# A change to a kernel

A Trainium2 kernel in raw Bass. Each change is traced through the code before it is run; then its result is given, and at the end why.

## The inputs

From the reference program:

~~~python
D_MODEL = 1024
BATCH = 1
SEQ = 512
DEPTH = 2
CTX_LEN = 256
GRID_W = 64
HEAD_DIM = 64
N_HEADS_A = 8
N_KV_A = 2
N_HEADS_B = 8
N_KV_B = 2
WINDOW = 128
BLOCK = 128
D_FF = -(-8 * D_MODEL // (3 * 256)) * 256
ROPE_THETA = 10000.0
NORM_EPS = 1e-6
NEG_INF = -1e30
Q_A = N_HEADS_A * HEAD_DIM
KV_A = N_KV_A * HEAD_DIM
Q_B = N_HEADS_B * HEAD_DIM
KV_B = N_KV_B * HEAD_DIM
IN_SIZES = (Q_A, KV_A, KV_A, Q_B, KV_B, KV_B, D_MODEL, D_MODEL)
IN_COLS = Q_A + 2 * KV_A + Q_B + 2 * KV_B + 2 * D_MODEL
ROPE_BASE = 10000.0
RW_HEADS = 4
RW_HEAD_DIM = 64
RW_DIM = RW_HEADS * RW_HEAD_DIM
RW_DECAY_RANK = 32
RW_A_RANK = 32
RW_V_RANK = 32
RW_GATE_RANK = 64
RW_GN_EPS = 64e-5
RW_IN = 3 * RW_DIM + RW_DECAY_RANK + RW_A_RANK + RW_GATE_RANK
RET_HEADS = 4
RET_HEAD_DIM = 64
RET_DIM = RET_HEADS * RET_HEAD_DIM
RET_CHUNK = 128
RET_IN = 4 * RET_DIM
MLA_HEADS = 8
MLA_NOPE = 64
MLA_ROPE = 32
MLA_V = 64
MLA_Q_RANK = 384
MLA_KV_RANK = 256
MLA_DIM = MLA_HEADS * MLA_V
ATTN_BLOCK = 128
def setup_inputs(seed=0):
    out = dict(first_inputs(seed))
    for name, value in second_inputs(seed + 1).items():
        if name != "x":
            out[name + "_2"] = value
    return out
def setup_inputs(seed=0):
    import zlib
    import numpy as np
    out = dict(_drawn_inputs(seed))
    spreads = {}
    factors = {'b_ada': 2.802,
     'norm1_g': 8.0,
     'norm2_g': 4.044,
     'q_norm_g': 8.0,
     'k_norm_g': 8.0,
     'sink_a': 8.0,
     'rw_w2_2': 3.706,
     'rw_a0_2': 3.879,
     'rw_k_k_2': 3.875,
     'rw_gn_w_2': 2.873,
     'rw_gn_b_2': 8.0,
     'rw_v0_2': 200.0,
     'mla_q_norm_2': 7.486,
     'mla_kv_norm_2': 4.463,
     'rw_v1_2': 8.0,
     'rw_v2_2': 8.0}
    for name, (base, spread) in spreads.items():
        noise = np.random.default_rng([zlib.crc32(name.encode()), seed]).standard_normal(out[name].shape)
        drawn = base * np.exp(spread * noise) if base else spread * noise
        out[name] = jnp.asarray(drawn.astype(out[name].dtype))
    for name, factor in factors.items():
        out[name] = (out[name] * factor).astype(out[name].dtype)
    return out
~~~

## The kernel

This version passes the check below. Parts that the changes do not touch are left out, as marked.

~~~python
from contextlib import ExitStack
import numpy as np
import concourse.bass as bass
from concourse import mybir
F32 = mybir.dt.float32
F32R = mybir.dt.float32r
I32 = mybir.dt.int32
ALU = mybir.AluOpType
ACT = mybir.ActivationFunctionType
AX_X = mybir.AxisListType.X
P = 128
D = 1024
KD = D // P
S = 512
C = 256
T = S + C
DEPTH = 2
HD = 64
# ... lines 19 to 25 left out
BANK = 512
UNIT = 1024
RING = 4
SPLIT = 2
ADA_COLS = 256
MOD_COLS = 56
Z_KA, Z_VA, Z_KB, Z_VB, Z_QA, Z_QB, Z_GA, Z_GB = 0, 1, 2, 3, 4, 8, 12, 20
# ... lines 33 to 37 left out
CHUNK = 64
# ... lines 39 to 59 left out
    at = 0
# ... lines 61 to 89 left out
        keys, queries = pair_order(2), order[pair_order(8)]
# ... lines 91 to 94 left out
        out.append(np.stack([gate, up], axis=1).reshape(-1, P, UNIT))
# ... lines 96 to 106 left out
        for part in range(2):
# ... lines 108 to 111 left out
        out.append(np.stack([gate, up], axis=1).reshape(-1, P, UNIT))
# ... lines 113 to 119 left out
    parts = {"final1": columns(a["final_norm_g"]), "final2": columns(a["final_norm_2"])}
# ... lines 121 to 146 left out
    before = i[:, None] < i[None, :]
# ... lines 148 to 155 left out
    before, after = np.where(i[None, :] >= i[:, None], 0.0, NEG), np.where(i[None, :] <= i[:, None], 0.0, NEG)
# ... lines 157 to 166 left out
    row, to = (i % CHUNK)[:, None], np.arange(CHUNK)[None, :]
# ... lines 168 to 186 left out
    at, where, rows = 0, {}, []
# ... lines 188 to 191 left out
    return np.ascontiguousarray(np.concatenate(rows, axis=1)), where
class Count:
    def __init__(self, sem):
        self.sem, self.base = sem, 0
    def at(self, n):
        return self.base + n
class Chain:
    def __init__(self, sem):
        self.sem, self.base, self.step, self.loop = sem, 0, 0, None
    def link(self, engine, ins):
        self.step += 1
        ins.then_inc(self.sem, 1)
        value = self.base + self.step
        engine.wait_ge(self.sem, value if self.loop is None else self.loop + value)
    def enter(self, i, per):
        self.base, self.step = self.base + self.step, 0
# ... lines 208 to 210 left out
        self.base, self.step, self.loop = self.base + times * self.per, 0, None
class Gemm:
    def __init__(self, tiles, body, units, parts, segs):
        self.tiles, self.body, self.units, self.parts, self.segs = tiles, body, units, parts, segs
        self.turns = (tiles - 2) // body if (tiles - 2) // body >= 2 else 0
def build(nc, dram, where, where1, where2, where3, n_units):
    with ExitStack() as ctx:
        counts = []
        def count(name):
            counts.append(Count(ctx.enter_context(nc.semaphore(name))))
            return counts[-1]
# ... lines 222 to 224 left out
        def at(name, shape, offset=None, dt=F32):
            if offset is None:
                offset = place["end"]
                place["end"] += -(-4 * int(np.prod(shape[1:])) // 32) * 32
            return nc.alloc_sbuf_tensor_at(name, shape, dt, offset=offset, align_bytes=32), offset
        ring, _ = at("ring", [P, RING, UNIT])
        xL, _ = at("xL", [P, KD, S])
        xC, _ = at("xC", [P, KD, C])
        hL, h_at = at("hL", [P, KD, S])
        hC, _ = at("hC", [P, KD, C])
        low, _ = at("low", [P, KD * T], h_at, F32R)
        high, high_at = at("high", [P, KD * T], None, F32R)
        arena, arena_at = at("arena", [P, Z_TILES * T])
        arena_r, _ = at("arena_r", [P, Z_TILES * T], arena_at, F32R)
        small, _ = at("small", [P, sum(n for _, n in where.values())])
        const, _ = at("const", [P, sum(n for _, n in where1.values())])
        mod, _ = at("mod", [P, MOD_COLS, 2])
        gain, _ = at("gain", [P, 2, KD, 2])
        eps, _ = at("eps", [P, 2])
        stat, _ = at("stat", [P, 32])
        neg_sink, _ = at("neg_sink", [P, 8])
        keep, _ = at("keep", [P, SHIFTED])
        decay_end, _ = at("decay_end", [P, 2, S // CHUNK])
        tmp, _ = at("tmp", [P, 2, T])
        work, work_at = at("work", [P, 2, T])
        rstd, _ = at("rstd", [P, 2, T])
        vtok, _ = at("vtok", [P, T // P, 2 * P])
        w_high, _ = at("w_high", [P, SPLIT, UNIT], work_at, F32R)
# ... lines 253 to 258 left out
        high_f, _ = at("high_f", [P, KD * T], high_at)
        low_f, _ = at("low_f", [P, KD * T], h_at)
        inv_rms, _ = at("inv_rms", [P, S], cond_at)
        const3, _ = at("const3", [P, sum(n for _, n in where3.values())], cond_at + 4 * S)
        inverses, _ = at("inverses", [P, 4, 2, 4, CHUNK], scan_at)
        related, _ = at("related", [P, 4, 4, CHUNK], scan_at + 8192)
        end_mix, _ = at("end_mix", [P, 4, 4, 2, CHUNK], scan_at + 12288)
        states, _ = at("states", [P, S // CHUNK, 2, CHUNK], scan_at + 20480)
        early, _ = at("early", [P, 4, 4, CHUNK], h_at)
        reads, _ = at("reads", [P, 4, 4, CHUNK], h_at + 4096)
        start_mix, _ = at("start_mix", [P, 4, 4, 2, CHUNK], h_at + 8192)
        ps = ctx.enter_context(nc.psum_tensor("ps", [P, 8 * BANK], F32))
# ... lines 271 to 290 left out
        chain_v, chain_s, chain_g = chain("chain_v"), chain("chain_s"), chain("chain_g")
# ... lines 292 to 298 left out
        def con(name):
            at, n = where1[name]
            return const[:, at:at + n]
        def bank(n, w=BANK):
# ... lines 303 to 325 left out
        def split_unit(act, dve, v, c, i, turns, w_high=w_high, w_low=w_low, SPLIT=SPLIT):
            slot, place = (stream["split"] + c) % SPLIT, (stream["used"] + c) % RING
            if act:
                wait_unit(act, stream["used"] + c, turns, i)
                if i is not None or stream["split"] + c >= SPLIT:
                    act.wait_ge(split_used.sem, v + (stream["split"] + 1 - SPLIT))
                act.activation(w_high[:, slot, :], ring[:, place, :], ACT.Copy).then_inc(unit_high.sem, 1)
            if dve:
                dve.wait_ge(unit_high.sem, v + (stream["split"] + 1))
                dve.tensor_tensor(w_low[:, slot, :], ring[:, place, :], w_high[:, slot, :].bitcast(F32),
                                  ALU.subtract).then_inc(unit_free.sem, 1)
# ... lines 337 to 343 left out
        def gemm_tensor(pe, g, inner=(), late=None):
# ... lines 345 to 365 left out
            def beside(t):
# ... lines 367 to 431 left out
        def split_hidden(where_to):
            first = KF * T
            out = []
            if where_to == "both":
                after = 6
                for k in range(KF):
                    if k < after:
                        hi = arena_r[:, first + k * T:first + (k + 1) * T]
                    else:
                        half, n = divmod(k - after, 8)
                        hi = (high, low)[half][:, n * T:(n + 1) * T]
# ... lines 443 to 457 left out
        class Modulation:
# ... lines 459 to 504 left out
            def finish_columns(self, dve, groups, sets):
                c0, n = 2 * self.block0, 2 * self.blocks
                for s in range(2):
                    for h in range(2):
                        got = groups[:, 32 * h:32 * h + n].rearrange("p (b s) -> p b s", s=2)[:, :, s]
                        out = mod[:, c0:c0 + n, s].rearrange("p (b h) -> p b h", h=2)[:, :, h]
                        bias = col(f"b_ada{self.l}", c0, n).rearrange("p (b h) -> p b h", h=2)[:, :, h]
# ... lines 512 to 552 left out
        class Rows:
# ... lines 554 to 582 left out
            def vector_parts(self, dve, t):
                for m in self.by_tile.get(t, ()):
                    n, s = self.steps[m]
                    _, to, both = self.jobs[n]
# ... lines 587 to 622 left out
        with nc.Block() as block:
            @block.sync
            def _(sync):
                sync.dma_start(small[:, :], dram["small"]).then_inc(params_in.sem, 16)
                sync.dma_start(const[:, :], dram["const1"]).then_inc(params_in.sem, 16)
                sync.dma_start(cond[:, :, :], dram["cond"]).then_inc(params_in.sem, 16)
                sync.dma_start(xL[:, :, :], dram["x"]).then_inc(tokens_in.sem, 16)
                sync.dma_start(xC[:, :, :], dram["ctx"]).then_inc(tokens_in.sem, 16)
                first_mod.sync(sync)
                load_units(sync, RING)
                sync.wait_ge(params_in.sem, 48)
            @block.tensor
            def _(pe):
                pe.wait_ge(left_s.sem, 1)
                for t in range(first_mod.hooks):
                    if t == 1:
                        pe.wait_ge(squares_sum.sem, KD - 1)
                        for b, at, w in ((5, 0, S), (6, S, C)):
                            mm = pe.matmul(bank(b, w), con("mean_all"), tmp[:, 1, at:at + w], start=True, stop=True)
                        mm.then_inc(pe_ready.sem, 1)
                    first_mod.tensor_parts(pe, t)
# ... lines 644 to 665 left out
            def _(act):
# ... lines 667 to 674 left out
                act.activation(tmp[:, 0, :], ps[:, 5 * BANK:5 * BANK + T], ACT.Abs_reciprocal_sqrt,
                               bias=eps[:, 0:1]).then_inc(act_ready.sem, 1)
# ... lines 677 to 680 left out
        left_v.base, left_s.base, params_in.base = 2, 1, 48
        squares_in.base, squares_sum.base, pe_ready.base, act_ready.base = KD, KD - 1, 1, 1
        def stream_segs(both):
            return [(0, S, xL)] + ([(S, C, xC)] if both else [])
        def last_norm(gain_of):
            with nc.Block() as block:
                @block.tensor
                def _(pe):
                    mean_of_squares(pe, [(0, 0, S)])
                @block.scalar
                def _(act):
                    act.wait_ge(pe_ready.sem, pe_ready.at(1))
                    act.activation(rstd[:, 0, 0:S], bank(0), ACT.Abs_reciprocal_sqrt, bias=eps[:, 0:1]).then_inc(act_ready.sem, 1)
                @block.vector
                def _(dve):
                    dve.wait_ge(act_ready.sem, act_ready.at(1))
                    inverse_root(dve, rstd[:, 0, 0:S], bank(0), EPS, rstd[:, 1, 0:S])
                    for k in range(KD):
                        dve.scalar_tensor_tensor(xL[:, k, :], xL[:, k, :], gain_of(k), rstd[:, 0, 0:S], ALU.mult,
                                                 ALU.mult).then_inc(vec_ready.sem, 1)
                @block.sync
                def _(sync):
                    for k in range(0, KD, 2):
                        sync.wait_ge(vec_ready.sem, vec_ready.at(k + 2))
                        sync.dma_start(dram["out"][:, k:k + 2, :], xL[:, k:k + 2, :]).then_inc(out_sent.sem, 16)
                    sync.wait_ge(out_sent.sem, 16 * KD // 2)
        class Norm:
# ... lines 708 to 723 left out
            def scalar(self, act, gemms, first):
                act.wait_ge(pe_ready.sem, pe_ready.at(1))
                act.activation(tmp[:, 0, 0:self.total], self.mean, ACT.Abs_reciprocal_sqrt,
                               bias=eps[:, 0:1]).then_inc(act_ready.sem, 1)
# ... lines 728 to 806 left out
        class LateNorm:
# ... lines 808 to 812 left out
            def high(self, act, k, own):
                act.activation(self.halves(k)[0], xL[:, k, :], ACT.Copy, scale=self.gain_of(k)).then_inc(high_ready.sem, 1)
            def low(self, dve, k, own):
                hi, lo = self.halves(k)
                dve.wait_ge(high_ready.sem, high_ready.at(own + k + 1))
                dve.scalar_tensor_tensor(lo, xL[:, k, :], self.gain_of(k), hi.bitcast(F32), ALU.mult,
                                         ALU.subtract).then_inc(low_ready.sem, 1)
            def squares(self, act, t):
# ... lines 821 to 823 left out
                for n, scale in enumerate((1.0, self.twice(t))):
# ... lines 825 to 828 left out
                    act.activation(dst, xL[:, t, :], ACT.Square, scale=scale).then_inc(squares_in.sem, 1)
# ... lines 830 to 839 left out
            def tensor(self, pe):
# ... lines 841 to 845 left out
                pe.matmul(bank(7), con("mean_all"), inv_rms[:, :], start=True, stop=True).then_inc(pe_ready.sem, 1)
            def scalar(self, act):
                if self.twice:
                    act.wait_ge(vec_ready.sem, vec_ready.at(1))
                    act.activation(inv_rms[:, :], bank(7), ACT.Abs_reciprocal_sqrt).then_inc(act_ready.sem, 1)
                    act.activation(first_root[:, :], bank(6), ACT.Abs_reciprocal_sqrt, bias=eps[:, 0:1]).then_inc(act_ready.sem, 1)
                else:
                    act.wait_ge(pe_ready.sem, pe_ready.at(1))
                    act.activation(inv_rms[:, :], bank(7), ACT.Abs_reciprocal_sqrt, bias=eps[:, 0:1]).then_inc(act_ready.sem, 1)
# ... lines 855 to 1005 left out
                def _(sync):
                    run(sync, "sync", stages, saved)
                @block.tensor
                def _(pe):
                    run(pe, "tensor", stages, saved)
                @block.vector
                def _(dve):
                    run(dve, "vector", stages, saved)
                @block.scalar
                def _(act):
                    run(act, "scalar", stages, saved)
                @block.gpsimd
                def _(pool):
                    run(pool, "gpsimd", stages, saved)
# ... lines 1020 to 1031 left out
        class ToZ(Evict):
# ... lines 1033 to 1036 left out
            def scalar(self, act, g, t, c):
                if g.on_scalar:
                    wait_tile(act, g, t)
                    act.activation(z[:, bass.ds(t + g.z0, 1), S:T].rearrange("p a t -> p (a t)"),
                                   bank(4 * (c % 2) + 1, C), ACT.Copy).then_inc(left_s.sem, 1)
# ... lines 1042 to 1052 left out
        class Heads:
# ... lines 1054 to 1057 left out
            values = {3: (Z_VA, 2), 5: (Z_VB, 2)}
# ... lines 1059 to 1076 left out
                        mm = pe.transpose(ps[:, b * BANK + n * P:b * BANK + n * P + P], z[:, tile, n * P:n * P + P], con("ident"))
# ... lines 1078 to 1091 left out
            def scalar_parts(self, act, t):
                if t - 1 in self.values:
                    tile, b = self.values[t - 1]
                    act.wait_ge(values_turned.sem, values_turned.at(1 + (tile == Z_VB)))
                    act.activation(z[:, tile, :], ps[:, b * BANK:b * BANK + T], ACT.Copy).then_inc(values_out.sem, 1)
# ... lines 1097 to 1103 left out
                if t - 2 in self.normed:
# ... lines 1105 to 1109 left out
                    act.activation(self.root[:, 0:w], ps[:, self.SUM * BANK:self.SUM * BANK + w], ACT.Abs_reciprocal_sqrt,
                                   bias=eps[:, 0:1]).then_inc(root_out.sem, 1)
            def vector_parts(self, dve, t):
# ... lines 1113 to 1131 left out
                if t in self.turned:
                    m, tile = self.of_turn.index(t), self.turned[t]
                    if tile in self.normed.values():
                        dve.wait_ge(normed_out.sem, normed_out.at(list(self.normed.values()).index(tile) + 1))
# ... lines 1136 to 1145 left out
            def gpsimd(self, pool):
                for m, tile in enumerate(self.turned.values()):
                    x = z[:, tile, 0:S]
                    pool.wait_ge(turn_sin.sem, turn_sin.at(m + 1))
                    chain_g.link(pool, pool.tensor_tensor(x, x, con("cos1"), ALU.mult))
                    pool.tensor_tensor(x, x, tmp[:, m % 2, 0:S], ALU.add).then_inc(turn_out.sem, 1)
            def finish(self):
                for c, n in ((values_turned, 2), (values_out, 2), (sq_out, 5), (mean_in, 5), (mean_read, 5), (root_out, 5), (normed_out, 5),
                             (turn_sin, 10), (turn_out, 10)):
                    c.base += n
        scores_in, max_out, exp_out, probs_out = (count(n) for n in ("scores_in", "max_out", "exp_out", "probs_out"))
# ... lines 1157 to 1163 stand in the diff
                return e * 1024 + (i % 2 * BANK if pairs[i]["keys"] <= BANK else 0)
            def clear_of(i):
                if i and (pairs[i]["keys"] > BANK or pairs[i - 1]["keys"] > BANK):
                    return i
                return max(0, i - 1)
            def sinks(i):
                return sum(pair["sink"] is not None for pair in pairs[:i])
            def begun(i):
                def count(i):
                    small = [pair["keys"] <= BANK for pair in pairs[i:i + 2]]
                    return min(n, i + 1 + (small == [True, True]))
# ... lines 1175 to 1177 left out
            with nc.Block() as block:
                @block.sync
                def _(sync):
                    for part in beside:
                        part.sync_parts(sync)
                @block.tensor
                def _(pe):
                    def scores(i):
                        pair = pairs[i]
                        for e in range(2):
                            if clear_of(i):
                                pe.wait_ge(exp_out.sem, exp_out.at(2 * (clear_of(i) - 1) + e + 1))
                            if pair["wide"] or e:
                                for c in range(len(pair["scores"][0])):
                                    for f in ((e,) if pair["wide"] else (0, 1)):
                                        q, k, at, w = pair["scores"][f][c]
                                        to = scores_at(i, f) + at
                                        mm = pe.matmul(ps[:, to:to + w], q, k, start=True, stop=True)
                                if pair["wide"]:
                                    mm.then_inc(scores_in.sem, 1)
                        if not pair["wide"]:
                            mm.then_inc(scores_in.sem, 2)
                    def turn(j):
                        pair = pairs[j]
                        tiles = pair["keys"] // P
                        for e in range(2):
                            pe.wait_ge(probs_out.sem, probs_out.at(2 * j + e + 1))
                            if j:
                                pe.wait_ge(turned_out.sem, turned_out.at(2 * j))
                            for m in range(tiles):
                                to = turned_at(j, e) + m * P
                                mm = pe.transpose(ps[:, to:to + P], probs[:, j % 3, e, m * P:m * P + P], con("ident"))
                            mm.then_inc(turned_in.sem, 1)
                    def values(j):
                        pair = pairs[j]
                        pe.wait_ge(turned_out.sem, turned_out.at(2 * j + 2))
                        if beside:
                            pe.wait_ge(heads_out.sem, heads_out.at(j + 1))
                        elif j:
                            pe.wait_ge(heads_copied.sem, heads_copied.at(j))
                        tiles = pair["keys"] // P
# ... lines 1219 to 1223 left out
                        mm.then_inc(heads_in.sem, 1)
# ... lines 1225 to 1236 left out
                def _(dve):
                    def maxima(i):
                        pair = pairs[i]
                        st, keys = stat[:, 8 * (i % 4):8 * (i % 4) + 8], pair["keys"]
                        for e in range(2):
                            dve.wait_ge(scores_in.sem, scores_in.at(2 * i + e + 1))
# ... lines 1243 to 1248 left out
                            if pair["sink"] is not None:
                                dve.tensor_scalar(st[:, 2 + e:3 + e], st[:, e:e + 1], -scale, pair["sink"][e][1],
                                                  ALU.mult, ALU.min).then_inc(max_out.sem, 1)
                            else:
                                dve.tensor_scalar(st[:, 2 + e:3 + e], st[:, e:e + 1], -scale, None,
                                                  ALU.mult).then_inc(max_out.sem, 1)
                    def normalize(j):
                        pair, st = pairs[j], stat[:, 8 * (j % 4):8 * (j % 4) + 8]
                        dve.wait_ge(exp_out.sem, exp_out.at(2 * j + 2))
                        if pair["sink"] is not None:
                            dve.wait_ge(sinks_out.sem, sinks_out.at(sinks(j + 1)))
                            chain_v.link(dve, dve.tensor_tensor(st[:, 4:6], st[:, 4:6], st[:, 6:8], ALU.add))
                        chain_v.link(dve, dve.reciprocal(st[:, 4:6], st[:, 4:6]))
# ... lines 1262 to 1275 stand in the diff
                        for m in begun(i):
                            maxima(m)
                        for part in beside:
                            part.vector_parts(dve, i)
                @block.scalar
                def _(act):
                    def copy(j, e):
                        keys = pairs[j]["keys"]
                        act.wait_ge(turned_in.sem, turned_in.at(2 * j + 2))
                        act.activation(probs[:, j % 3, e, 0:keys], ps[:, turned_at(j, e):turned_at(j, e) + keys],
                                       ACT.Copy).then_inc(turned_out.sem, 1)
                    def exponent(i, e):
                        pair, st = pairs[i], stat[:, 8 * (i % 4):8 * (i % 4) + 8]
                        keys = pair["keys"]
                        act.wait_ge(max_out.sem, max_out.at(2 * i + e + 1))
                        if i >= 3:
                            act.wait_ge(heads_in.sem, heads_in.at(i - 2))
                        act.activation(probs[:, i % 3, e, 0:keys], ps[:, scores_at(i, e):scores_at(i, e) + keys],
                                       ACT.Exp, bias=st[:, 2 + e:3 + e], scale=scale,
                                       accum_out=st[:, 4 + e:5 + e]).then_inc(exp_out.sem, 1)
                    def sink(i):
                        pair, st = pairs[i], stat[:, 8 * (i % 4):8 * (i % 4) + 8]
                        for e in range(2):
                            ins = act.activation(st[:, 6 + e:7 + e], pair["sink"][e][0], ACT.Exp, bias=st[:, 2 + e:3 + e])
                        ins.then_inc(sinks_out.sem, 1)
                    def heads(j):
                        act.wait_ge(heads_in.sem, heads_in.at(j + 1))
                        return act.activation(pairs[j]["y"], ps[:, O_AT:O_AT + P], ACT.Copy)
                    def clear():
                        return act.activation(ps[:, O_AT:O_AT + P], con("ident"), ACT.Copy, scale=0.0)
                    if beside:
                        clear().then_inc(heads_out.sem, 1)
                    for i in range(n + 2):
                        if i < n:
                            exponent(i, 0)
                            exponent(i, 1)
                            if pairs[i]["sink"] is not None:
                                sink(i)
                        if i == n:
                            split_unit(act, None, 0, 0, None, 0)
# ... lines 1316 to 1324 stand in the diff
                                part.scalar_parts(act, i)
                            if beside:
                                act.wait_ge(heads_copied.sem, heads_copied.at(i - 1))
                                clear().then_inc(heads_out.sem, 1)
                            if i == n:
                                split_unit(act, None, 1, 1, None, 0)
                @block.gpsimd
                def _(pool):
                    def split(y, hi, lo):
                        chain_g.link(pool, pool.tensor_copy(hi, y))
                        pool.tensor_tensor(lo, y, hi.bitcast(F32), ALU.subtract)
                    for parts in more:
                        split(*parts)
                    for j, pair in enumerate(pairs):
                        pool.wait_ge(heads_copied.sem, heads_copied.at(j + 1))
                        split(pair["y"], *pair["halves"])
            for part in beside:
                part.finish()
            heads_copied.base += n
            heads_out.base += bool(beside)
            sinks_out.base += sinks(n)
# ... lines 1346 to 1351 stand in the diff
            ctx_tiles = [S // P, S // P + 1]
            def v_of(branch, e, tiles):
                return [z[:, (Z_VA, Z_VB)[branch], m * P + e * HD:m * P + e * HD + HD] for m in tiles]
            for pair in range(4):
                sink = [(col(f"sink{l}", pair + 4 * e), neg_sink[:, pair + 4 * e:pair + 4 * e + 1]) for e in range(2)]
                for n in range(S // P):
# ... lines 1358 to 1360 left out
                    scores = [[(z[r, Z_QA + pair, n * P:n * P + P], z[r, Z_KA, near[0] * P:near[0] * P + w], 0, w),
                               (z[r, Z_QA + pair, n * P:n * P + P], z[r, Z_KA, S:T], w, C)] +
                              [(z[r, Z_QA + pair, n * P:n * P + P], z[r, Z_KA, m * P:m * P + P], w + C, P) for m in after]
                              for r in halves]
                    keys = w + C + len(after) * P
                    first = 0 if n else P
# ... lines 1367 to 1374 stand in the diff
                for n in range(C // P if l == 0 else 0):
                    for branch, (zq, zk) in enumerate(((Z_QA, Z_KA), (Z_QB, Z_KB))):
                        own.append({"scores": [[(z[r, zq + pair, S + n * P:S + n * P + P], z[r, zk, S:T], 0, C)] for r in halves],
                                    "mask": None, "keys": C, "wide": False, "sink": sink if branch == 0 else None,
                                    "y": hC[:, 4 * branch + pair, n * P:n * P + P],
                                    "halves": (z_r[:, zq + pair, S + n * P:S + n * P + P],
                                               loC[:, 4 * branch + pair, n * P:n * P + P]),
                                    "values": [v_of(branch, e, ctx_tiles) for e in range(2)]})
            return pairs + own
# ... lines 1384 to 1524 left out
        def gemm(tiles, body, units, parts, segs, split, on_scalar=False):
# ... lines 1526 to 1528 left out
        def mlp(both, gate, normed, halves, after, beside=None, later=None, also=()):
# ... lines 1530 to 1589 left out
        def place_at(first, n=1):
            return arena[:, first:first + n * UNIT]
        cond0 = place_at(Z_GB * T + 5 * T - 2 * UNIT, 2)
        rows0 = Rows(row_jobs[:3 * KD],
                     {1: 2, 2: 2, 3: 4, 4: 4, 5: 2, 6: 4, 7: 2, 8: 4, 9: 1, 10: 3, 11: 2, 12: 3, 13: 1, 14: 4, 15: 1, 16: 3, 17: 4, 18: 2},
                     cond0, [place_at(Z_GB * T + 5 * T - 4 * UNIT + n * UNIT) for n in range(2)], ps[:, 6 * BANK:8 * BANK], 1,
                     [(19, 0, 2 * KD, 3 * KD, 2 * KD, 2, 1)], True, 18)
# ... lines 1597 to 1603 stand in the diff
                                          ([(None, z_r[:, Z_QA + k, S:T], loC[:, k, :])] if both else []) for k in range(KD)])
            out = gemm(KD, 4, 1, K8, segments(both), [sums.halves(k, both) for k in range(KD)])
            out.z0 = 0
            merge.z0 = 0
            cond1, cond2 = place_at(0, 2), place_at(KF * T - 2 * UNIT, 2)
            rows1 = Rows(row_jobs[3 * KD:] + later[:4], {t: 3 for t in range(KD)}, cond1,
# ... lines 1610 to 1627 left out
        def flat(m):
            return m.rearrange("p a t -> p (a t)")
# ... lines 1630 to 1633 left out
        W_L, W_LW, W_A, W_G, W_KK, W_KP = (pair_array(n) for n in range(6))
# ... lines 1635 to 1639 left out
        class Prepare(Evict):
# ... lines 1641 to 1647 left out
            def scalar(self, act, g, t, c):
                if t < SHIFTED:
# ... lines 1650 to 1652 left out
                    act.activation(tmp[:, t % 2, 1:S + 1], z2[:, t, :], ACT.Copy,
                                   scale=col(f"mu{self.l}", t)).then_inc(mixed.sem, 1)
# ... lines 1655 to 1704 left out
            def scalar_parts(self, act, t):
# ... lines 1706 to 1721 left out
                elif t == 5:
# ... lines 1723 to 1726 left out
                    if l > 0:
                        act.wait_ge(v_rank.sem, v_rank.at(1))
                        act.activation(self.rank_v, ps[0:RW_V, 1 * BANK:2 * BANK], ACT.Copy).then_inc(v_in.sem, 1)
# ... lines 1730 to 1740 left out
                elif t in (14, 15, 17, 18):
                    n = (14, 15, 17, 18).index(t)
                    dst, scale = ((t0, 1.0), (t1, 1.0), (t0, -1.0), (t1, 1.0))[n]
                    act.wait_ge(expo_in.sem, expo_in.at(n + 1))
                    act.activation(dst, dst if n in (0, 3) else W_L, ACT.Exp, scale=scale).then_inc(expo_out.sem, 1)
            def tables(self, tile):
                return (cos_mla, sin_mla) if tile == Z2_KR else (cos_ret, sin_ret)
            def turn(self, dve, t):
                m, tile = list(self.turned).index(t), self.turned[t]
                dve.wait_ge(left_v.sem, left_v.at(tile + 1))
                if m >= 2:
                    dve.wait_ge(turn_out.sem, turn_out.at(m - 1))
                for q in range(4):
                    here, there = slice(32 * q, 32 * q + 32), slice(32 * (q ^ 1), 32 * (q ^ 1) + 32)
                    ins = dve.tensor_tensor(tmp[there, m % 2, 0:S], z2[here, tile, :], self.tables(tile)[1][here, :], ALU.mult)
                ins.then_inc(turn_sin.sem, 1)
# ... lines 1757 to 1762 left out
            def vector_parts(self, dve, t):
# ... lines 1764 to 1810 left out
                elif t == 13:
                    dve.tensor_tensor(t0, W_L, W_LW, ALU.subtract).then_inc(expo_in.sem, 2)
# ... lines 1813 to 1819 left out
                elif t == 16:
# ... lines 1821 to 1824 left out
                    for n in range(2):
                        by_chunk = W_L[:, n, :].rearrange("p (c t) -> p c t", t=CHUNK)
                        end = by_chunk[:, :, CHUNK - 1:CHUNK].to_broadcast([P, S // CHUNK, CHUNK])
# ... lines 1828 to 1855 left out
        class Latents:
# ... lines 1857 to 1876 left out
            def root(self, act, m):
# ... lines 1878 to 1880 left out
                act.activation(self.places(m)[2], bank(self.BANK_AT), ACT.Abs_reciprocal_sqrt, bias=eps[:, 0:1],
                               scale=D / (P * self.groups[m][1])).then_inc(lat_root.sem, 1)
# ... lines 1883 to 1902 left out
        def rwkv_scan(l):
# ... lines 1904 to 1916 left out
            end = whole(W_KP).rearrange("p (q j t) -> p q j t", j=2, t=CHUNK)
            by_chunk = W_L.rearrange("p j (n c t) -> p c n j t", n=tiles, c=2)
            chunks = 2 * tiles
            PRODUCTS, TOKENS, PARTS, LEVELS, EARLY, READS = (2, 4, 6), 0, 2, 4, 6, 0
            SOLVED, STEPS, CHAIN_AT = (7, 7, 7, 2), (6, 6, 4, 2), 6 * BANK + 384
            def mask(name, times=4):
# ... lines 1923 to 1935 left out
            with nc.Block() as block:
# ... lines 1937 to 2098 left out
                def _(pool):
                    for n in range(tiles):
                        pool.wait_ge(mats_out.sem, mats_out.at(3 * n + 1))
                        every = inverses[:, n].rearrange("p k h t -> p (k h) t")
                        pool.tensor_tensor(every, every, mask("eye", 8), ALU.add).then_inc(eye_out.sem, 1)
# ... lines 2104 to 2234 left out
        def mixers(l):
# ... lines 2236 to 2268 left out
            with nc.Block() as block:
                @block.sync
                def _(sync):
                    load_units(sync, u0 + 5 + RING)
                @block.tensor
                def _(pe):
# ... lines 2275 to 2311 left out
                    def turn(src, b):
                        for n in range(tiles):
                            for j in range(2):
                                at = b * BANK + (2 * n + j) * P
                                mm = pe.transpose(ps[:, at:at + P], src[:, j, n * P:n * P + P], con("ident"))
                        mm.then_inc(ret_tok.sem, 1)
                    def scores(half):
                        for n in (2 * half, 2 * half + 1):
                            for j in range(2):
                                for e in range(2):
                                    at = (SCORES[half] + e) * BANK + (2 * (n % 2) + j) * P
                                    mm = pe.matmul(ps[:, at:at + P], K[halves[e], j, n * P:n * P + P],
                                                   Q[halves[e], j, n * P:n * P + P], start=True, stop=True)
                        mm.then_inc(ret_s.sem, 1)
# ... lines 2326 to 2381 left out
                def _(pool):
                    late = lambda m: m[:, :, P:S].rearrange("p j (n t) -> p j n t", t=P)
                    decay = con2("q_decay").rearrange("p (j t) -> p j t", j=2).unsqueeze(2).to_broadcast([P, 2, tiles - 1, P])
                    def queries_cos(m):
                        wait_up(pool, ROTATE[m])
                        pool.tensor_tensor(rope_x[:, m, :], rope_x[:, m, :], cos_mla, ALU.mult).then_inc(rope_cos.sem, 1)
                    pool.tensor_tensor(late(q_late), late(Q), decay, ALU.mult).then_inc(ret_q.sem, 1)
                    queries_cos(0)
                    queries_cos(1)
                @block.scalar
                def _(act):
# ... lines 2393 to 2395 left out
                    def shared(e):
# ... lines 2397 to 2525 left out
        def second_projection(l, normed, beside=None):
# ... lines 2527 to 2553 left out
    parts = constants2()
# ... lines 2555 to 2580 left out
~~~

## The check

Each version is built for the chip and then run in the instruction-level simulator with its race detector on. The run must end, and the outputs must be finite and agree with the reference within bounds. A version can fail by a data race, a semaphore race, a deadlock, NaN or inf, wrong values, a read of memory that it has not written, or a refusal by the build. The simulator fills memory that was never written with NaN and refuses most reads of bytes that still belong to an earlier tile. The race detector takes semaphore waits and drains, with what follows from them, as order. Queue order serves between TensorE's matmuls and transposes, except in the row-tile case below; on another engine it does not order a compute instruction's write after an earlier compute instruction's read, whatever the distance. It also counts as data races, when nothing orders them, two engines on one PSUM bank and 32-partition quadrant, reads included; two matmuls from different row tiles of one tiling mode into one bank and quadrant; and two Pool instructions in which different Q7 cores both read or both write the same 16 partitions, the cores being counted from each operand's start partition. A wait on an engine's compute instruction covers its earlier compute instructions. Most reads of SBUF or PSUM bytes last written under another tensor's name are refused, padding included.

## Change 1, to the kernel above

~~~diff
--- before.py
+++ after.py
@@ -1157,7 +1157,7 @@
         sinks_out, heads_copied = count("sinks_out"), count("heads_copied")
         turned_in, turned_out, heads_in, heads_out = (count(n) for n in ("turned_in", "turned_out", "heads_in", "heads_out"))
         probs = at("probs", [P, 3, 2, T], high_at)[0]
-        def attention(pairs, scale, beside=(), more=(), heads_on_vector=False):
+        def attention(pairs, scale, beside=(), more=()):
             n = len(pairs)
             T_AT, O_AT = 2048, 3584 + 384
             def scores_at(i, e):
@@ -1262,14 +1262,9 @@
                         for e in range(2):
                             p = probs[:, j % 3, e, 0:pair["keys"]]
                             dve.tensor_scalar(p, p, st[:, 4 + e:5 + e], None, ALU.mult).then_inc(probs_out.sem, 1)
-                    def heads(j):
-                        dve.wait_ge(heads_in.sem, heads_in.at(j + 1))
-                        dve.tensor_copy(pairs[j]["y"], ps[:, O_AT:O_AT + P]).then_inc(heads_copied.sem, 1)
                     for i in range(n + 3):
                         if 0 <= i - 1 < n:
                             normalize(i - 1)
-                        if heads_on_vector and i >= 3:
-                            heads(i - 3)
                         if i == n:
                             split_unit(None, dve, 0, 0, None, 0)
                             split_unit(None, dve, 1, 1, None, 0)
@@ -1316,9 +1311,7 @@
                         if 0 <= i - 1 < n:
                             copy(i - 1, 0)
                             copy(i - 1, 1)
-                        if heads_on_vector and i == n + 1:
-                            split_unit(act, None, 1, 1, None, 0)
-                        if i >= 2 and not heads_on_vector:
+                        if i >= 2:
                             ins = heads(i - 2)
                             ins.then_inc(heads_copied.sem, 1)
                             for part in beside:
@@ -1346,6 +1339,175 @@
             for c, m in ((scores_in, 2), (max_out, 2), (exp_out, 2), (probs_out, 2), (turned_in, 2), (turned_out, 2),
                          (heads_in, 1), (heads_out, int(bool(beside)))):
                 c.base += m * n
+        shared_bank = count("shared_bank")
+        def attention_by_bank(pairs, scale, heads_on_vector=False):
+            n = len(pairs)
+            T_AT, O_AT = 6 * BANK, 7 * BANK
+            chunks = [-(-2 * pair["keys"] // BANK) for pair in pairs]
+            chunk0 = [sum(chunks[:i]) for i in range(n + 1)]
+            def scores_at(i, e):
+                return (i % 2) * 3 * BANK + e * (T if pairs[i]["keys"] > BANK else BANK)
+            def sinks(i):
+                return sum(pair["sink"] is not None for pair in pairs[:i])
+            def large(i):
+                return sum(pair["keys"] > BANK for pair in pairs[:i])
+            def flat(i):
+                return probs[:, i % 3].rearrange("p e t -> p (e t)")
+            def of_head(i, e):
+                return flat(i)[:, e * pairs[i]["keys"]:(e + 1) * pairs[i]["keys"]]
+            def chunk(i, c):
+                return c * BANK, min((c + 1) * BANK, 2 * pairs[i]["keys"])
+            with nc.Block() as block:
+                @block.tensor
+                def _(pe):
+                    def scores(i):
+                        pair = pairs[i]
+                        if i >= 2:
+                            pe.wait_ge(exp_out.sem, exp_out.at(2 * (i - 2) + 2))
+                        for c in range(len(pair["scores"][0])):
+                            for f in ((0, 1) if c % 2 == 0 else (1, 0)):
+                                q, k, at, w = pair["scores"][f][c]
+                                to = scores_at(i, f) + at
+                                shared = pair["keys"] > BANK and (f, c) == (0, len(pair["scores"][0]) - 1)
+                                if shared:
+                                    pe.wait_ge(shared_bank.sem, shared_bank.at(large(i + 1)))
+                                mm = pe.matmul(ps[:, to:to + w], q, k, start=True, stop=True)
+                                if pair["keys"] > BANK and (f, c) == (1, 0):
+                                    mm.then_inc(shared_bank.sem, 1)
+                        mm.then_inc(scores_in.sem, 2)
+                    def turn(j, c):
+                        first, end = chunk(j, c)
+                        pe.wait_ge(probs_out.sem, probs_out.at(2 * j + (1 if end <= pairs[j]["keys"] else 2)))
+                        if chunk0[j] + c:
+                            pe.wait_ge(turned_out.sem, turned_out.at(chunk0[j] + c))
+                        for at in range(first, end, P):
+                            to = T_AT + at - first
+                            mm = pe.transpose(ps[:, to:to + P], flat(j)[:, at:at + P], con("ident"))
+                        mm.then_inc(turned_in.sem, 1)
+                    def values(j):
+                        pair = pairs[j]
+                        pe.wait_ge(turned_out.sem, turned_out.at(chunk0[j + 1]))
+                        if j:
+                            pe.wait_ge(heads_copied.sem, heads_copied.at(j))
+                        tiles = pair["keys"] // P
+                        for m in range(tiles):
+                            for e in range(2):
+                                mm = pe.matmul(ps[e * HD:e * HD + HD, O_AT:O_AT + P], pair["values"][e][m],
+                                               of_head(j, e)[:, m * P:m * P + P], start=(m == 0), stop=(m == tiles - 1))
+                        mm.then_inc(heads_in.sem, 1)
+                    scores(0)
+                    scores(1)
+                    for i in range(1, n + 2):
+                        j = i - 1
+                        if j < n:
+                            turn(j, 0)
+                        if i + 1 < n:
+                            scores(i + 1)
+                        if j < n and chunks[j] > 1:
+                            turn(j, 1)
+                        if j >= 1:
+                            values(j - 1)
+                        if j < n and chunks[j] > 2:
+                            turn(j, 2)
+                @block.vector
+                def _(dve):
+                    def maxima(i):
+                        pair = pairs[i]
+                        st, keys = stat[:, 8 * (i % 4):8 * (i % 4) + 8], pair["keys"]
+                        dve.wait_ge(scores_in.sem, scores_in.at(2 * i + 2))
+                        for e in range(2):
+                            part = ps[:, scores_at(i, e):scores_at(i, e) + keys]
+                            if pair["mask"] is not None:
+                                chain_v.link(dve, dve.tensor_tensor_reduce(
+                                    part, part, pair["mask"], 1.0, -3e38, ALU.add, ALU.max, st[:, e:e + 1]))
+                            else:
+                                chain_v.link(dve, dve.tensor_reduce(st[:, e:e + 1], part, AX_X, ALU.max))
+                            if pair["sink"] is not None:
+                                dve.tensor_scalar(st[:, 2 + e:3 + e], st[:, e:e + 1], -scale, pair["sink"][e][1],
+                                                  ALU.mult, ALU.min).then_inc(max_out.sem, 1)
+                            else:
+                                dve.tensor_scalar(st[:, 2 + e:3 + e], st[:, e:e + 1], -scale, None,
+                                                  ALU.mult).then_inc(max_out.sem, 1)
+                    def normalize(j):
+                        pair, st = pairs[j], stat[:, 8 * (j % 4):8 * (j % 4) + 8]
+                        dve.wait_ge(exp_out.sem, exp_out.at(2 * j + 2))
+                        if pair["sink"] is not None:
+                            dve.wait_ge(sinks_out.sem, sinks_out.at(sinks(j + 1)))
+                            chain_v.link(dve, dve.tensor_tensor(st[:, 4:6], st[:, 4:6], st[:, 6:8], ALU.add))
+                        chain_v.link(dve, dve.reciprocal(st[:, 4:6], st[:, 4:6]))
+                        for e in range(2):
+                            p = of_head(j, e)
+                            dve.tensor_scalar(p, p, st[:, 4 + e:5 + e], None, ALU.mult).then_inc(probs_out.sem, 1)
+                    def heads(j):
+                        dve.wait_ge(heads_in.sem, heads_in.at(j + 1))
+                        dve.tensor_copy(pairs[j]["y"], ps[:, O_AT:O_AT + P]).then_inc(heads_copied.sem, 1)
+                    maxima(0)
+                    for i in range(n + 3):
+                        if 0 <= i - 1 < n:
+                            normalize(i - 1)
+                        if i == n:
+                            split_unit(None, dve, 0, 0, None, 0)
+                            split_unit(None, dve, 1, 1, None, 0)
+                        if heads_on_vector and i >= 3:
+                            heads(i - 3)
+                        if i + 1 < n:
+                            maxima(i + 1)
+                @block.scalar
+                def _(act):
+                    def copy(j, c):
+                        first, end = chunk(j, c)
+                        act.wait_ge(turned_in.sem, turned_in.at(chunk0[j] + c + 1))
+                        act.activation(flat(j)[:, first:end], ps[:, T_AT:T_AT + end - first], ACT.Copy).then_inc(turned_out.sem, 1)
+                    def exponent(i, e):
+                        pair, st = pairs[i], stat[:, 8 * (i % 4):8 * (i % 4) + 8]
+                        act.wait_ge(max_out.sem, max_out.at(2 * i + e + 1))
+                        if i >= 3:
+                            act.wait_ge(heads_in.sem, heads_in.at(i - 2))
+                        act.activation(of_head(i, e), ps[:, scores_at(i, e):scores_at(i, e) + pair["keys"]],
+                                       ACT.Exp, bias=st[:, 2 + e:3 + e], scale=scale,
+                                       accum_out=st[:, 4 + e:5 + e]).then_inc(exp_out.sem, 1)
+                    def sink(i):
+                        pair, st = pairs[i], stat[:, 8 * (i % 4):8 * (i % 4) + 8]
+                        for e in range(2):
+                            ins = act.activation(st[:, 6 + e:7 + e], pair["sink"][e][0], ACT.Exp, bias=st[:, 2 + e:3 + e])
+                        ins.then_inc(sinks_out.sem, 1)
+                    def heads(j):
+                        act.wait_ge(heads_in.sem, heads_in.at(j + 1))
+                        act.activation(pairs[j]["y"], ps[:, O_AT:O_AT + P], ACT.Copy).then_inc(heads_copied.sem, 1)
+                    for i in range(n + 2):
+                        j = i - 1
+                        if i < n:
+                            exponent(i, 0)
+                        if 0 <= j < n:
+                            copy(j, 0)
+                        if i < n:
+                            exponent(i, 1)
+                        if i == n:
+                            split_unit(act, None, 0, 0, None, 0)
+                        if 0 <= j < n and chunks[j] > 1:
+                            copy(j, 1)
+                        if i < n and pairs[i]["sink"] is not None:
+                            sink(i)
+                        if i >= 2 and not heads_on_vector:
+                            heads(i - 2)
+                        if 0 <= j < n and chunks[j] > 2:
+                            copy(j, 2)
+                        if i == n:
+                            split_unit(act, None, 1, 1, None, 0)
+                @block.gpsimd
+                def _(pool):
+                    for j, pair in enumerate(pairs):
+                        y, (hi, lo) = pair["y"], pair["halves"]
+                        pool.wait_ge(heads_copied.sem, heads_copied.at(j + 1))
+                        chain_g.link(pool, pool.tensor_copy(hi, y))
+                        pool.tensor_tensor(lo, y, hi.bitcast(F32), ALU.subtract)
+            heads_copied.base += n
+            sinks_out.base += sinks(n)
+            shared_bank.base += large(n)
+            turned_in.base += chunk0[n]
+            turned_out.base += chunk0[n]
+            for c, m in ((scores_in, 2), (max_out, 2), (exp_out, 2), (probs_out, 2), (heads_in, 1)):
+                c.base += m * n
         def pairs1(l):
             pairs, own = [], []
             halves = (slice(0, HD), slice(HD, 2 * HD))
@@ -1367,8 +1529,8 @@
                     pairs.append({"scores": scores, "mask": con("mask_band")[:, first:first + keys], "keys": keys,
                                   "wide": False, "sink": sink, "y": hL[:, pair, n * P:n * P + P], "halves": (z_r[:, Z_QA + pair, n * P:n * P + P], loL[:, pair, n * P:n * P + P]),
                                   "values": [v_of(0, e, near + ctx_tiles + after) for e in range(2)]})
-                    pairs.append({"scores": [[(z[r, Z_QB + pair, n * P:n * P + P], z[r, Z_KB, 0:S], 0, S),
-                                              (z[r, Z_QB + pair, n * P:n * P + P], z[r, Z_KB, S:T], S, C)] for r in halves],
+                    pairs.append({"scores": [[(z[r, Z_QB + pair, n * P:n * P + P], z[r, Z_KB, a:b], a, b - a) for a, b in parts]
+                                             for r, parts in zip(halves, (((0, S), (S, T)), ((0, C), (C, T))))],
                                   "mask": None, "keys": T, "wide": False, "sink": None, "y": hL[:, 4 + pair, n * P:n * P + P],
                                   "halves": (z_r[:, Z_QB + pair, n * P:n * P + P], loL[:, 4 + pair, n * P:n * P + P]),
                                   "values": [v_of(1, e, range(T // P)) for e in range(2)]})
@@ -1597,7 +1759,7 @@
         project([input_projection(0, Shifted(lambda k, s: gain[:, 0, k, s:s + 1], lambda k, s: mod[:, k, s:s + 1]), [CondRows(cond0, 0), rows0])])
         for l in range(DEPTH):
             both = l == 0
-            attention(pairs1(l), HD ** -0.5, heads_on_vector=True)
+            attention_by_bank(pairs1(l), HD ** -0.5)
             sums = Merge()
             merge = gemm(KD, 4, 1, [[(0, k, k) for k in range(4)], [(0, 4 + k, 4 + k) for k in range(4)]],
                          segments(both), [[(None, z_r[:, Z_QA + k, 0:S], loL[:, k, :])] +
~~~

### Trace

1. The diff by hunk.
- Hunks 1 to 3 remove `heads_on_vector` from `attention`: the DVE `heads` and one `split_unit` branch go.
- Hunk 4 adds `shared_bank` and `attention_by_bank`: scores in banks 0-2 or 3-5, `T_AT` bank 6, `O_AT` bank 7, `probs` viewed flat, counts by chunk.
- Hunk 5 cuts head 1's large scores at `C`: (0,256), (256,768).
- Hunk 6 calls `attention_by_bank(pairs1(l), HD ** -0.5)`, so ACT copies the heads.

2. Old `attention`. The removed lines ran only under `heads_on_vector`; with it false, `i >= 2 and not heads_on_vector` equals `i >= 2`. Any other caller is in lines left out. The removed wait on `heads_in` remains in ACT's `heads`.

3. Pair order and chunks. Band pairs (keys at most 512, by the old `small` logic; `near` and `w` are left out) alternate with large pairs (768), so the odd pairs among the first 32 are large. In layer 0, 16 pairs of 256 keys follow. Chunks: 384 or 512 keys give 2, 768 gives 3, 256 gives 1.

4. Score layout for large pair 1, base 1536 (bank 3). Head 0 covers 1536-2304: c=0 is 1536-2048 (bank 3), c=1 is 2048-2304 (bank 4). Head 1 starts at 2304: c=0 is 2304-2560 (bank 4), c=1 is 2560-3072 (bank 5). No matmul crosses a bank. Heads use partitions 0-63 and 64-127, two row tiles, and both write bank 4. Issue order is (0,0), (1,0), (1,1), (0,1). Matmul (1,0) does `mm.then_inc(shared_bank.sem, 1)`; (0,1) is preceded by `pe.wait_ge(shared_bank.sem, shared_bank.at(large(2)))` = 1. For pair 3 the value is 2, for pair 31 it is 16, equal to `large(n)`. The two writes within one pair are ordered. The last `mm` is (0,1), which carries only `scores_in`. Across pairs, `exp_out.at(2*(i-2)+2)` follows the earlier scores through `scores_in` and `max_out`. Small pairs put head 0 in bank 0 or 3 and head 1 in bank 1 or 4, apart.

5. Do DVE and ACT meet on bank 4? For pair 1, `maxima(1)` runs e=0: `tensor_reduce` over 1536-2304, then `max_out` to 3; e=1: `tensor_reduce` over 2304-3072 (banks 4, 5), then `max_out` to 4. ACT's `exponent(1, 0)` waits `max_out.at(2*1+0+1)` = 3 and reads 1536-2304, banks 3 and 4, on all 128 partitions. That wait alone does not cover DVE's second read of bank 4. The Trainium skill, "PSUM — Partial Sum Buffer", states that a ScalarE read and a VectorE read on one bank and quadrant collide even on disjoint columns. The question is whether another wait of ACT follows `maxima(1)` e=1.

6. DVE order: `maxima(0)`; i=0: `maxima(1)`; i=1: `normalize(0)`, `maxima(2)`; i=2: `normalize(1)`, `maxima(3)`. So `maxima(m)` runs at trip m-1, after `normalize(m-2)` and before `normalize(m-1)`.
ACT order: i=0: `exponent(0,0)`, `exponent(0,1)`, `sink(0)`; i=1: `exponent(1,0)`, `copy(0,0)`, `exponent(1,1)`, `copy(0,1)`.
Before `exponent(1,0)` ACT has waited on `max_out` 1, 2, 3 and nothing else inside the block; `heads_in` is skipped since 1 < 3. The highest DVE instruction covered is the `tensor_scalar` of `maxima(1)` e=0. In the other direction, DVE's e=1 reduce follows only `scores_in.at(4)` and its own chain, and cannot follow `exp_out` 3, which it first awaits in `normalize(1)`. ACT's read of 2048-2304 and DVE's read of 2304-2560, both bank 4, are unordered: a PSUM bank conflict.

7. A middle large pair, i=3. Before `exponent(3,0)` ACT ran trip 2: `copy(1,·)` waits `turned_in`, which follows `probs_out` from `normalize(1)`; `heads(0)` follows `values(0)`. It also waits `heads_in.at(1)`. `normalize(1)` precedes `maxima(3)` on DVE, so none of these covers `maxima(3)` e=1. PE's `scores(3)` comes before that reduce and does not cover it either. The same conflict returns for every large pair up to 31. The detector judges by missing order, so the finding holds on every schedule.

8. Small pairs: `exponent(i,0)` reads bank 0 or 3 while DVE's e=1 works on bank 1 or 4, including the masked in-place write. Separate banks. PE's `scores(i)` overwrites after `exp_out.at(2*(i-2)+2)`, which follows both `max_out` values of pair i-2.

9. Does a deadlock come before pair 1? PE: `scores(0)`, `scores(1)` need only `shared_bank`, raised by PE's own earlier matmul. DVE `maxima(0)`, `maxima(1)` wait `scores_in` 2 and 4. ACT trip 0 waits `max_out` 1, 2. All are met, so the run reaches step 6. Later: PE trip 1 has `turn(0,0)` (`probs_out` from `normalize(0)`, needing `exp_out` 2 and the sink), `scores(2)` (`exp_out` 2), `turn(0,1)` (`turned_out` 1 from `copy(0,0)`, after `exponent(1,0)`). Trip 2: `turn(1,0)` needs `normalize(1)`, after `maxima(2)` and `exp_out` 4; `values(0)` precedes `heads(0)`, and `turn(1,2)` precedes `copy(1,2)` in matching order. The order is consistent.

10. Banks 6 and 7. `turn(j,c)` waits `turned_out.at(chunk0[j]+c)`, all earlier copies; `copy` waits `turned_in` one higher. For pair 1, `chunk0[1]` = 2, so the waits are 2, 3, 4. `values(j)` waits `heads_copied.at(j)` before rewriting bank 7; ACT's `heads` waits `heads_in.at(j+1)`. The two heads of `values` write partitions 0-63 and 64-127 with `start=(m == 0)`, different quadrants, all operands starting at partition 0.

11. `probs` slots. Chunk (0,512) of pair 1 waits `probs_out` 2j+1 since 512 ≤ 768; chunk (512,1024) waits 2j+2. For 384 keys chunk (0,512) ends past 384 and waits 2j+2. `copy` overwrites `flat(j)` after the transposes that read it. `exponent(i)` reuses slot i%3 after `heads_in.at(i-2)`, that is `values(i-3)`. Every `probs` byte read was written by `exponent` under that name.

12. `stat` slot reuse: `maxima(4)` writes `st[:, 0:4]` after `normalize(2)`, which waited `exp_out` and `sinks_out` past pair 0. `exponent(4)` writes `st[:, 4:6]` after `max_out` 9, covering `normalize(0)`. Ordered by those waits. Two increments on separate matmuls and PE waiting on its own semaphore use the printed forms. One new semaphore is added; the total is in lines left out.

13. Weighing. The `shared_bank` wait orders the two row tiles on bank 4 but not the two readers. In the first layer at pair 1, `exponent(1,0)` on ACT and the e=1 `tensor_reduce` of `maxima(1)` on DVE both read bank 4 with no wait between them. No deadlock or unwritten read was found ahead of it. The version should fail by a data race, a PSUM bank conflict between ACT and DVE.

Verdict before the run: it fails with a data race (chance of passing: 5 in 100).

### Result

The version failed with a data race.

~~~text
PsumBankConflict: PSUM bank conflict (core 0): Activation READ(ps) and the earlier DVE READ(ps) both use PSUM bank 4, partitions 0-31, and nothing orders them: the earlier instruction is DVE instruction #294 and engine Activation is only synchronized with DVE instructions through #293.
Prior Instruction I-3894 : DVE TensorReduce out=[dt.float32@stat_63_set+9:[[32, 128], [1, 1]]] in=[dt.float32@ps_set+2304:[[4096, 128], [1, 768]]] op=AluOpType.max axis=AxisListType.X  update:S[chain_v]++1
Current Instruction I-4544 : ACT Activation wait:S[max_out]>=3 out=[dt.float32@probs_310_set+1536:[[4608, 128], [1, 768]], dt.float32@stat_63_set+12:[[32, 128], [1, 1]]] in=[dt.float32@ps_set+1536:[[4096, 128], [1, 768]], dt.float32@stat_63_set+10:[[32, 128], [1, 1]], 0.125, 0] func=ActivationFunctionType.Exp  update:S[exp_out]++1
~~~

## Trying a fix

Steps 5 and 6 found this fault. `I-3894` is head 1's reduce of `maxima(1)` at 2304, and `I-4544` is `exponent(1, 0)` at 1536, waiting only for `max_out` 3. Large pairs need both maxima before either exponent. Small pairs use separate banks and can keep their waits.

~~~diff
--- before.py
+++ after.py
@@ -1461,5 +1461,5 @@
                     def exponent(i, e):
                         pair, st = pairs[i], stat[:, 8 * (i % 4):8 * (i % 4) + 8]
-                        act.wait_ge(max_out.sem, max_out.at(2 * i + e + 1))
+                        act.wait_ge(max_out.sem, max_out.at(2 * i + (2 if pair["keys"] > BANK else e + 1)))
                         if i >= 3:
                             act.wait_ge(heads_in.sem, heads_in.at(i - 2))
~~~

For pair 1, `exponent(1, 0)` now waits for `max_out` 4, after the DVE read of 2304-3072, so the readers of bank 4 are ordered; the same holds for every large pair. `maxima(i)` depends on `scores(i)` and earlier exponents, never on `exponent(i, 0)`, so no cycle arises and no count changes. A second fault that the early stop hid, perhaps around left-out lines, is the remaining risk, and it looks small. Chance of passing: 89 in 100.

The patched version passed the check.

The pass confirms that the added wait orders the two readers and brings no deadlock in the simulator; the patched version was not run on a chip. The patch cures the fault. It gives up the overlap of `exponent(i, 0)` with head 1's maximum for pairs above `BANK`, and keeps it for small pairs. The old `attention` needs no such mend, since its heads' scores share no bank. No run tested hunks 1 to 3 alone.

## Why change 1 failed

The rule that decides the case is in the Trainium skill, "PSUM — Partial Sum Buffer": two engines on one bank and quadrant collide, reads included, even on disjoint columns. By that page, on a chip, reads of bank 4 by both engines at the same time would end in status 1004 and mostly return wrong data (not run). In `attention` the same per-head wait was safe because the heads lie 1024 columns apart (`e * 1024`).

The trace in hindsight. Steps 5 and 6 decided it, and they hold. Step 3's bound on the band pairs is unsupported: the old `small` test does not fix their keys, and `keys = w + C + len(after) * P` would give 640, above `BANK`, for two near tiles and one after tile. The values 2 and 16 in step 4, and step 8's layout for every band pair, are therefore unproven. Steps 3, 4 and 10 rested on left-out lines (`near`, `w`) for band pairs of at most 512 keys and `chunk0[1]` = 2; step 12 left the semaphore total open. The message confirms pair 1 as large at base 1536. The patched version differs in one wait, chosen by `pair["keys"]` and so right whichever band pairs are large; in the simulator the `shared_bank` ordering, the chunk counts and the semaphore total therefore hold. The trace named no second fault.

To carry over. When a new PSUM layout packs two heads so that they share a bank and a quadrant, check every pair of engines there, readers included: a per-head wait is then enough only if it, or another wait, also orders the other engine's access to the shared bank for the other head.
